# A change to a kernel

A Trainium2 kernel in Tile. Each change is traced through the code before it is run; then its result is given, and at the end why.

## The inputs

From the reference program:

~~~python
D_MODEL = 1024
BATCH = 1
SEQ = 512
DEPTH = 1
GRID_W = 64
CTX_LEN = 256
MIX_W = D_MODEL
GDN_W = MIX_W // 2
GDN_DK = 128
GDN_DV = 128
GDN_HEADS = GDN_W // GDN_DV
SSM_W = MIX_W - GDN_W
SSM_HEADDIM = 64
SSM_HEADS = SSM_W // SSM_HEADDIM
SSM_GROUPS = 2
SSM_STATE = 128
SHORT_CONV = 3
CHUNK = 64
D_FF = ((8 * D_MODEL // 3 + 127) // 128) * 128
FFN_CONV = 3
EPS = 1e-6
GDN_SPLITS = (GDN_HEADS * GDN_DK, GDN_HEADS * GDN_DK, GDN_HEADS * GDN_DV, GDN_W, 2 * GDN_HEADS, 2 * GDN_HEADS)
SSM_SPLITS = (SSM_W, SSM_W, SSM_GROUPS * SSM_STATE, SSM_GROUPS * SSM_STATE, 2 * SSM_HEADS)
IN_DIM = sum(GDN_SPLITS) + sum(SSM_SPLITS)
GDN_CONV_CH = 2 * GDN_HEADS * GDN_DK + GDN_HEADS * GDN_DV
SSM_CONV_CH = SSM_W + 2 * SSM_GROUPS * SSM_STATE
DEPTH_2 = 2
Q_BLOCK = 128
N_A = DEPTH_2 // 2
N_B = DEPTH_2 - N_A
ALPHA = (2.0 * DEPTH_2) ** 0.25
BETA = (8.0 * DEPTH_2) ** -0.25
A_HEAD_DIM = 64
A_HEADS = D_MODEL // A_HEAD_DIM
LORA_W = 64
LORA_A = 64
LORA_G = 128
def setup_inputs(seed=0):
    out = dict(first_inputs(seed))
    for name, value in second_inputs(seed + 1).items():
        if name != "x":
            out[name + "_2"] = value
    return out
def setup_inputs(seed=0):
    import zlib
    import numpy as np
    out = dict(_drawn_inputs(seed))
    spreads = {}
    factors = {'ctx': 3.745,
     'c_ctx': 5.155,
     'b_ada': 3.844,
     'norm1_g': 2.746,
     'gdn_norm_g': 6.624,
     'ssm_conv_b': 7.277,
     'ssm_D': 35.432,
     'ssm_norm_g': 4.793,
     'norm2_g': 3.63,
     'ffn_conv_b': 8.0,
     'a_w1_2': 8.0,
     'a_w2_2': 8.0,
     'a_a0_2': 7.003,
     'a_k_k_2': 19.452,
     'a_k_a_2': 5.488,
     'a_lnx_g_2': 5.904,
     'a_lnx_b_2': 8.0,
     'b_subln_g_2': 5.179}
    for name, (base, spread) in spreads.items():
        noise = np.random.default_rng([zlib.crc32(name.encode()), seed]).standard_normal(out[name].shape)
        drawn = base * np.exp(spread * noise) if base else spread * noise
        out[name] = jnp.asarray(drawn.astype(out[name].dtype))
    for name, factor in factors.items():
        out[name] = (out[name] * factor).astype(out[name].dtype)
    return out
~~~

## The kernel

This version passes the check below. Parts that the changes do not touch are left out, as marked.

~~~python
import math
from contextlib import contextmanager
import numpy as np
import concourse.bass as bass
from concourse import mybir
F32 = mybir.dt.float32
F32R = mybir.dt.float32r
AF = mybir.ActivationFunctionType
ALU = mybir.AluOpType
AX = mybir.AxisListType
PSUM = bass.MemoryType.PSUM
DRAM = bass.MemoryType.DRAM
# ... lines 13 to 75 left out
def _pack(i):
# ... lines 77 to 98 left out
    a["w_ada"] = _wt(i["w_ada"][0])
# ... lines 100 to 115 left out
    vec = {
        "rowp": rowp, "c": _cm(i["c"][0]), "cc": _cm(i["c_ctx"]), "b_ada": _cm(i["b_ada"][0]),
# ... lines 118 to 132 left out
def weave(*streams):
    done, parked = {}, []
    heap = [(0.0, i, g) for i, g in enumerate(streams)]
    while heap:
        heap.sort(key=lambda e: e[:2])
        t, i, g = heap.pop(0)
        try:
            y = next(g)
        except StopIteration:
            continue
        if isinstance(y, str):
            done[y] = t
            heap.append((t, i, g))
# ... lines 146 to 148 left out
        elif isinstance(y, tuple):
            if all(n in done for n in y):
                heap.append((max([t] + [done[n] for n in y]), i, g))
            else:
                parked.append((t, i, g, y))
        else:
            heap.append((t + y, i, g))
    assert not parked, [e[3] for e in parked]
def schedule(cost, *streams):
# ... lines 158 to 161 left out
    while live or parked:
# ... lines 163 to 171 left out
        before = dict(cost)
        try:
            y = next(g)
# ... lines 175 to 180 left out
        if isinstance(y, str):
            done.add(y)
            live.append((end, i, g))
        elif isinstance(y, tuple):
            parked.append((end, i, g, lambda y=y: all(n in done for n in y)))
        elif callable(y):
            parked.append((end, i, g, y))
        elif y is not None:
            live.append((end + y, i, g))
class Net:
    PERM = {"x": 8, "acc": 1, "s1": 1, "wr": 2, "wl": 2, "wh": 2, "small": 6, "vn": 4, "st": 10,
# ... lines 192 to 199 left out
    def phase(self, banks=None, **bufs):
        self.n += 1
        kw = {"bufs": 1, "reuse_waits": "tile"}
        with self.tc.tile_pool(name=f"phase{self.n}", **kw) as p:
            self.pools.append((p, bufs))
            if banks:
                assert sum(banks.values()) <= 8
                with self.tc.tile_pool(name=f"banks{self.n}", space=PSUM, **kw) as self.ps:
                    self.banks = banks
                    yield
            else:
                yield
            self.pools.pop()
    def tile(self, tag, shape=(128, L), dt=F32):
        self.n += 1
        pool, bufs = next((p, b[tag]) for p, b in reversed(self.pools) if tag in b)
        return pool.tile(list(shape), dt, tag=tag, name=f"{tag}_{self.n}", bufs=bufs)
    def keep(self, name, shape, dt=F32):
        self.n += 1
        return self.pk.tile(list(shape), dt, tag=name, name=f"{name}_{self.n}", bufs=1)
    def scratch(self, name, shape, bufs=1):
        self.n += 1
        return self.pd.tile(list(shape), F32, tag=name, name=f"{name}_{self.n}", bufs=bufs)
    def bank(self, tag="mm"):
        self.n += 1
        return self.ps.tile([128, 512], F32, tag=tag, name=f"{tag}_{self.n}", bufs=self.banks[tag])
    def C(self, k, lo=0, hi=None):
        o, w = self.coff[k]
        return self.cst[:, o + lo:o + (w if hi is None else hi)]
    def V(self, k, lo=0, n=None):
        o, w = self.voff[k]
        return self.vec[:, o + lo:o + (w if n is None else lo + n)]
    def show(self, name, ap):
        if name in self.dbg:
            self.nc.sync.dma_start(self.dbg[name], ap)
# ... lines 235 to 239 left out
    def mm(self, out, l, r, **kw):
        full = l.dtype == F32R and r.shape[-1] >= 256
        self.spend("pe", out, 0.0, 2400.0 if full else 600.0 if l.shape[-1] > 64 else 790.0)
        self.last_mm = self.nc.tensor.matmul(out, l, r, **kw).ins
# ... lines 244 to 255 left out
    def tt(self, out, a, b, op):
        self.spend("dve", out, 0.06, 960.0)
        self.nc.vector.tensor_tensor(out, a, b, op=op)
# ... lines 259 to 269 left out
    def unit(self, src, kt=8, tags=("wh", "wl")):
# ... lines 271 to 287 left out
    def mm3(self, ps, wh, wl, ah, al, first, last):
        mm = self.mm
        mm(ps, wh, ah, start=first, stop=False)
        mm(ps, wh, al, start=False, stop=False)
        mm(ps, wl, ah, start=False, stop=last)
    def gemm(self, ps, w, acts, kt=8):
# ... lines 294 to 296 left out
    def acts_of(self, k):
        if k == len(self.acts):
            self.acts.append((self.tile("a", dt=F32R), self.tile("a", dt=F32R)))
# ... lines 300 to 304 left out
    def last_gemms(self, srcs, acts, add, stats, prepare, tags, following=()):
        self.acts, us, kt = [], [], len(acts)
        for i, t in enumerate(TOKENS):
            for m in range(8):
                if i == 0:
                    us.append(self.unit(srcs[m], kt, tags[m]))
# ... lines 311 to 318 left out
    def first_gemms(self, srcs, prepare, ready, banks=None):
        us = self.units + [self.unit(w, tags=("wh", "wl") if i < 2 else ("wx", "wx"))
                           for i, w in enumerate(srcs) if i >= len(self.units)]
        self.units = []
        ps = [self.bank(b) for b in banks or ["mm"] * len(srcs)]
# ... lines 324 to 342 left out
    def add_square(self, acc, x, first, n=L):
        if first:
            self.act(acc, x, AF.Square)
        else:
            s = self.tile("se", (128, n))
            self.act(s, x, AF.Square)
            self.tt(acc, acc, s, ALU.add)
    def rstd_of(self, acc, n=L):
        ps = self.bank("l2")[:, :n]
        self.mm(ps, self.C("ones"), acc, start=True, stop=True)
        r = self.tile("lt", (128, n))
        self.act(r, ps, AF.Ln, scale=1.0 / 1024, bias=self.C("val", 0, 1))
        self.act(r, r, AF.Exp, scale=-0.5)
        return r
    def rms_stats(self, t):
        ps, acc = self.bank("l2")[:, t], self.acc[:, t]
        self.mm(ps, self.C("ones"), acc, start=True, stop=True)
        self.act(acc, ps, AF.Ln, scale=1.0 / 1024, bias=self.C("val", 0, 1))
# ... lines 361 to 363 left out
        if m == 0 and t.start == 0:
            self.acc = self.tile("acc")
        self.add_square(self.acc[:, t], x, m == 0, 256)
    def silu_gate(self, out, x, n=L):
        e = self.tile("se", (128, n))
        self.act(e, x, AF.Exp, scale=-1.0)
        self.sigmoid_tail(e)
        self.tt(out, x, e, ALU.mult)
    def sigmoid_tail(self, e):
        self.ts(e, e, 1.0, ALU.add, 1e19, ALU.min)
        self.act(e, e, AF.Ln)
        self.act(e, e, AF.Exp, scale=-1.0)
    def run(self):
        tc, nc = self.tc, self.nc
        nc.scalar.preload_act_table_set("natural_log_exp_and_others")
        with tc.tile_pool(name="perm", bufs=1) as self.pk, \
                tc.tile_pool(name="dscratch", bufs=1, space=DRAM) as self.pd:
            self.pools = [(self.pk, self.PERM)]
            self.setup()
            for f in (self.block1, self.ffn, self.rwkv, self.mlp0, self.attention, self.mlp1):
                f()
                if self.stop == f.__name__:
                    return
    def setup(self):
        nc = self.nc
        self.vec = self.keep("vec", self.a["vec"].shape)
        nc.sync.dma_start(self.vec, self.a["vec"])
        self.cst = self.keep("cst", self.a["cst"].shape)
        nc.scalar.dma_start(self.cst, self.a["cst"])
        self.selr = self.keep("selr", [128, 64], F32R)
        self.round(self.selr, self.C("sel"))
    def conditions(self):
        e = self.tile("small", (128, 16))
        self.act(e[:, 0:8], self.V("c"), AF.Exp, scale=-1.0)
        self.act(e[:, 8:16], self.V("cc"), AF.Exp, scale=-1.0)
        self.ts(e, e, 1.0, ALU.add)
        self.recip(e, e)
        self.cs = self.keep("csilu", (128, 8, 2))
        self.tt(self.cs[:, :, 0], self.V("c"), e[:, 0:8], ALU.mult)
        self.tt(self.cs[:, :, 1], self.V("cc"), e[:, 8:16], ALU.mult)
    def norm1(self):
        nc = self.nc
        self.mod, modc = self.keep("mod", (128, 48)), self.keep("modc", (128, 16))
        gx, gc = self.tile("small", (128, 8)), self.tile("small", (128, 8))
        sc, sx = self.tile("acc", (128, LC)), self.tile("s1")
        cn, xn = [], []
        for k in range(4):
            t = self.tile("sA", (128, 2, LC))
            nc.scalar.dma_start(t, self.a["ctxT"][k * 256:(k + 1) * 256, :].rearrange("(a p) t -> p a t", p=128))
            cn += [t[:, 0], t[:, 1]]
        for k in range(KT):
            xn.append(self.tile("x"))
            nc.scalar.dma_start(xn[k], self.a["xT"][k * 128:(k + 1) * 128, :])
        for k in range(KT):
            self.add_square(sc, cn[k], k == 0, LC)
        for k in range(KT):
            self.add_square(sx, xn[k], k == 0, L)
        rc, rx = self.rstd_of(sc, LC), self.rstd_of(sx, L)
        tags = (["pq"] * 2 + ["ps", "a"]) * 8
        self.hc, self.hx = [], []
        for q in range(4):
            two = slice(2 * q, 2 * q + 2)
            ps = self.bank("pA")[:, 0:8].rearrange("p (i m t) -> p i m t", i=2, t=2)
            for m in range(2):
                for i in range(2):
                    for half in range(2):
                        w = self.tile(tags.pop(0), (128, 4, 128))
                        nc.sync.dma_start(w, self.a["w_ada"][8 * i + 2 * q + m, :, 4 * half:4 * half + 4])
                        for k in range(4):
                            self.mm(ps[:, i, m], w[:, k], self.cs[:, 4 * half + k], start=half + k == 0, stop=half + k == 4)
            for mod, g, t in ((modc, gc, 1), (self.mod, gx, 0)):
                mv = mod[:, 0:16].rearrange("p (i m) -> p i m", i=2)[:, :, two]
                self.tt(mv, ps[:, :, :, t], self.V("b_ada", 0, 16).rearrange("p (i m) -> p i m", i=2)[:, :, two], ALU.add)
                self.stt(g[:, two], mv[:, 1], 1.0, self.V("n1")[:, two], ALU.add, ALU.mult)
            for k in (2 * q, 2 * q + 1):
                t = self.tile("hc", (128, 2, LC), F32R)
                self.hc.append((t[:, 0], t[:, 1]))
                self.hx.append((self.tile("a", dt=F32R), self.tile("a", dt=F32R)))
                for v, g, r, mod, (hi, lo) in ((cn[k], gc, rc, modc, self.hc[k]), (xn[k], gx, rx, self.mod, self.hx[k])):
                    self.stt(v, v, g[:, k:k + 1], r, ALU.mult, ALU.mult)
# ... lines 444 to 469 stand in the diff
        nc = self.nc
        self.conditions()
        self.norm1()
        self.P, self.rows, self.pair, self.G = {}, {}, {}, {}
        self.S, self.mix = {}, []
        def run(g):
            for _ in g:
                pass
        def proj(*names):
            for n in names:
                self.project(n.rstrip('0123456789'), int(n[-1]) if n[-1].isdigit() else 0)
# ... lines 481 to 495 stand in the diff
        def so(): run(self.ssd_out(self.H))
        proj("small")
        rs("c", LC)
        rs("x", L)
        proj("k0", "v0", "k1", "v1")
# ... lines 501 to 516 stand in the diff
        self.ssd_gate()
    def projections(self):
        order = [("small", 0)]
        for h in range(4):
            order += [("k", h), ("v", h)]
        order += [("xs", i) for i in range(4)] + [("B", i) for i in range(2)]
        order += [("zg", i) for i in range(4)] + [("zs", i) for i in range(4)] + [("C", 0), ("C", 1)] + [("q", i) for i in range(4)]
        for nm, i in order:
            self.project(nm, i)
            yield 5.2 if nm in ("q", "C", "zg", "zs") else 7.7
            yield f"{nm}{i}"
    def gdn_c(self):
        for h in (0, 2):
            yield ("rowsc", f"v{h + 1}")
            yield from self.gdn_prep("c", (h, h + 1), "sA", "pA")
            yield from self.gdn_chain("c", (h, h + 1), "sA", "pA")
            yield f"Sc{h}"
    def gdn_x(self, h0):
        tag, bk = (("sA", "pA"), ("a", "mm"))[h0]
        yield ("rowsx", "Sc2", "q3")
        yield 30.0 * h0
        for h in (h0, h0 + 2):
            yield from self.gdn_prep("x", (h,), tag, bk)
            yield from self.gdn_chain("x", (h,), tag, bk)
    def ssd(self):
        yield ("rowsc", "B1", "Sc0")
        yield from self.ssd_states("c", LC, None)
        yield ("rowsx", "q3", "ada2")
        yield from self.ssd_states("x", L, self.H)
        yield from self.ssd_out(self.H)
    COLS = {"small": 0, "k": 1, "v": 5, "q": 9, "xs": 13, "B": 17, "C": 19, "zg": 21, "zs": 25}
    def project(self, nm, i):
        w = self.unit(self.a["w_in"][self.COLS[nm] + i])
        for which, acts, n in (("c", self.hc, LC), ("x", self.hx, L)):
            if which == "c" and nm in ("q", "C", "zg", "zs"):
                continue
            ps = self.bank()[:, :n]
            self.gemm(ps, w, acts)
            if nm == "small":
                o = self.tile("sA", (64, n))
                self.act(o, ps[:64], AF.Identity, scale=self.C("sgn")[:64], bias=self.V("rowp", 1, 1)[:64])
            elif nm in ("zg", "zs"):
                o = self.tile("ct")
                self.silu_gate(o, ps, n)
                self.P[which, nm, i] = self.scratch("spz", (128, n), 8)
                self.nc.sync.dma_start(self.P[which, nm, i], o)
                continue
            else:
                if which == "c":
                    if i % 2 == 0:
# ... lines 567 to 573 stand in the diff
                    self.conv3(t, ps, [self.V("gcw", 12 * y + j, 1) for y in range(3)], None, n)
                else:
                    j = {"xs": 0, "B": 4, "C": 6}[nm] + i
                    self.conv3(t, ps, [self.V("scw", 8 * y + j, 1) for y in range(3)], self.V("scb", j, 1), n)
                self.silu_gate(o, t, n)
                if nm in ("q", "k"):
                    self.l2norm(o, n, 128.0 ** -0.5 if nm == "q" else 1.0)
            self.P[which, nm, i] = o
            self.show(f"{which}_{nm}{i}", o)
    def conv3(self, t, ps, w, b, n):
        if b is None:
            self.act(t, ps, AF.Copy, scale=w[1])
        else:
            self.act(t, ps, AF.Identity, scale=w[1], bias=b)
        self.stt(t[:, 1:n], ps[:, 0:n - 1], w[0], t[:, 1:n], ALU.mult, ALU.add)
        self.stt(t[:, 0:n - 1], ps[:, 1:n], w[2], t[:, 0:n - 1], ALU.mult, ALU.add)
    def l2norm(self, o, n, scale):
        t = self.tile("lt", (128, n))
        self.act(t, o, AF.Square)
        ps = self.bank("l2")[:, :n]
        self.mm(ps, self.C("ones"), t, start=True, stop=True)
        self.act(t, ps, AF.Ln, bias=self.C("val", 0, 1))
        self.act(t, t, AF.Exp, scale=-0.5)
        self.stt(o, o, scale, t, ALU.mult, ALU.mult)
    def row_scalars(self, which, n):
        nc = self.nc
        yield ("small0",)
        y = self.P[which, "small", 0]
        t, sp, val, gcum = (self.tile("sA", (64, n)) for _ in range(4))
        coef = self.tile("small", (128, 1))
        self.act(coef, self.V("rowp", 0, 1), AF.Exp)
        self.ts(coef, coef, -1.0, ALU.mult)
        self.stt(t, y, -1.0, y, ALU.mult, ALU.min)
        self.act(t, t, AF.Exp)
        self.act(t, t, AF.Ln, bias=1.0)
        self.stt(sp, y, 0.0, t, ALU.max, ALU.add)
        self.ts(val, sp, coef[:64], ALU.mult)
        self.ts(t, sp, 1e-19, ALU.max)
        self.act(t, t, AF.Ln)
        yield 5.0
        rm = self.tile("sA", (64, n))
        self.copy(rm.rearrange("p (b i) -> p b i", i=128),
                              self.C("rmask")[0:64].unsqueeze(1).to_broadcast([64, n // 128, 128]))
        nc.vector.tensor_tensor_scan(gcum[0:32], rm[0:32], val[0:32], 0.0, ALU.mult, ALU.add)
        nc.vector.tensor_tensor_scan(gcum[32:64, ::-1], rm[32:64, ::-1], val[32:64, ::-1], 0.0, ALU.mult, ALU.add)
        yield 3.0
        ra, rb = self.tile("sA", (128, n)), self.tile("sA", (128, n))
        self.copy(ra[0:64], gcum)
        self.ts(y, val, self.C("mb")[:64], ALU.mult)
        self.stt(ra[64:128], t, self.C("md")[:64], y, ALU.mult, ALU.add)
        for off, cs in ((0, 64), (64, 128)):
            for d in range(2):
                g = gcum[32 * d:32 * d + 32].rearrange("p (c i) -> p c i", i=cs)
                last = g[:, :, cs - 1:cs] if d == 0 else g[:, :, 0:1]
                o = rb[off + 32 * d:off + 32 * d + 32].rearrange("p (c i) -> p c i", i=cs)
                self.tt(o, last.to_broadcast([32, n // cs, cs]), g, ALU.subtract)
        yield 4.0
        nb = n // 128
        tk = self.tile("AB", (128, nb, 2, 128))
        for b in range(0, nb, 2):
            pst = self.bank("pA")
            for bb in (b, b + 1):
                for v, src in enumerate((ra, rb)):
                    o = ((bb - b) * 2 + v) * 128
                    self.tr(pst[:, o:o + 128], src[:, bb * 128:(bb + 1) * 128], self.C("ident"))
            self.act(tk[:, b:b + 2].rearrange("p a b c -> p (a b c)"), pst, AF.Copy)
        rh = self.keep("rh" + which, (128, n), F32R)
        self.round(rh[0:64], gcum)
        self.tt(rh[64:128], gcum, rh[0:64].bitcast(F32), ALU.subtract)
        v = tk.rearrange("p b v (h d r) -> p v h d r b", h=2, d=2)
        gb, ke, kd, sb, xd = (self.keep(nm + which, (128, 2, h, nb)) for nm, h in
                              (("gbias", 4), ("kesc", 4), ("kdsc", 4), ("sbias", 8), ("xsc", 8)))
        for d in range(2):
            self.tt(gb[:, d], v[:, 0, 1, d, 4:8], v[:, 0, 0, d, 0:4], ALU.subtract)
            self.tt(kd[:, d], v[:, 0, 1, d, 4:8], v[:, 1, 0, d, 0:4], ALU.add)
            self.tt(sb[:, d], v[:, 0, 1, d, 8:16], v[:, 0, 0, d, 8:16], ALU.subtract)
            self.tt(xd[:, d], v[:, 0, 1, d, 8:16], v[:, 1, 1, d, 8:16], ALU.add)
            self.act(ke[:, d], v[:, 0, 0, d, 0:4], AF.Exp)
        self.act(kd, kd, AF.Exp)
        self.act(xd, xd, AF.Exp)
# ... lines 654 to 659 left out
    def inverse(self, src, masks, dirs, tag, bk, out=None, rows=("AB", "AB")):
# ... lines 661 to 665 left out
        D, off = (self.tile(tag, (128, nb, 64)) for _ in range(2))
        self.tt(D, src, mask(masks[0]), ALU.mult)
        comp, U16, pr = (self.tile("small", (128, nb, 16)) for _ in range(3))
        nc.vector.tensor_reduce(comp, D.rearrange("p b (r i) -> p b i r", r=4), AX.X, ALU.add)
        AB = self.broadcast_rows(flat(comp), rows)
# ... lines 671 to 673 left out
        for j in range(15):
            for lo, hi, d in dirs:
# ... lines 676 to 678 left out
                self.tt(o, AB(jj)[:, lo:hi, a:z], U16[:, lo:hi, jj:jj + 1].to_broadcast([128, hi - lo, z - a]), ALU.mult)
# ... lines 680 to 686 left out
        def prod(l, r):
            ps = self.bank(bk)
# ... lines 689 to 694 left out
        ps = prod(lambda b, s: off[s, b], T)
        FT = [self.tile(tag, (128, 4, 2, 64)) for _ in range(2)]
# ... lines 697 to 714 left out
    def broadcast_rows(self, comp, tags):
# ... lines 716 to 719 left out
        AB = [self.tile(tag, (128, n, 128)) for tag in tags]
        for i, t in enumerate(AB):
            nc.sync.dma_start(t.rearrange("p j b -> p (j b)"),
                              bass.AP(tensor=sd.tensor, offset=sd.offset + 128 * n * i, ap=[[2048, 8], [0, 16], [1, 128 * n]]))
        return lambda j: AB[j // n][:, j % n].rearrange("p (b i) -> p b i", i=16)
    def gdn_prep(self, which, heads, tag, bk):
# ... lines 726 to 733 left out
        mm, ident = self.mm, self.C("ident")
# ... lines 735 to 738 left out
        for src, dst in ((kT, ktok), (vT, vtok)):
            ps = self.bank(bk)
# ... lines 741 to 744 left out
        G = self.bank(bk)
# ... lines 746 to 756 left out
        for d in range(2):
            ps = self.bank(bk)
# ... lines 759 to 765 left out
            gl.append(g1)
# ... lines 767 to 772 left out
            if x:
# ... lines 774 to 776 left out
                wq = [self.tile(tag, (128, 2, 4, 64)) for _ in range(2)]
# ... lines 778 to 783 left out
            WQ.append(wq)
            yield 3.5
        UB = [self.tile(tag, (128, 4, 128)) for _ in range(2)]
        for t in UB:
            self.clear(t)
        yield from self.inverse(AT, ("m16", "nmo"), ((0, 4, 0), (4, 8, 1)), tag, bk, UB, ("x",) * 4 if tag == "a" else ("AB",) * 2)
# ... lines 790 to 796 left out
        for d in range(2):
            pw, pu = self.bank(bk), self.bank(bk)
# ... lines 799 to 808 left out
            ut.append(u1)
            kd.append(scaled("kd", d))
            yield 2.5
        self.G[which, h0] = (WQ, QK, kd, gl, ut)
    def gdn_chain(self, which, heads, tag, bk):
        nc, S = self.nc, self.S
        x, h0 = which == "x", heads[0]
        nbh = 4 // len(heads)
        mm = self.mm
        WQ, QK, kd, gl, ut = self.G.pop((which, h0))
        nch = 2 * nbh
        O = [self.tile(tag, (128, 4, 128)) for _ in range(2)] if x else None
        for step in range(nch):
            for i, h in enumerate(heads):
                for d in range(2):
# ... lines 824 to 827 left out
                    s0 = S.get((h, d))
                    ps = self.bank(bk)
# ... lines 830 to 840 left out
                    if not (x and step == nch - 1):
                        p2 = ps[:, 128:256]
                        mm(p2, kd[d][W, b, :], vn[W], start=True, stop=True)
                        s1 = self.tile("S", (128, 128))
# ... lines 845 to 848 left out
                        S[h, d] = s1
# ... lines 850 to 855 left out
        else:
            for h in heads:
                self.show(f"S{h}0", S[h, 0])
                self.show(f"S{h}1", S[h, 1])
    def gdn_gate(self, h):
        nc = self.nc
        o = self.P["o", h]
        ms = self.tile("st", (128, 4))
        for b in range(4):
            sq = self.tile("vn", (128, 128))
            self.act(sq, o[:, b], AF.Square, accum_out=ms[:, b:b + 1])
        self.act(ms, ms, AF.Ln, scale=1.0 / 128, bias=self.C("val", 0, 1))
        self.act(ms, ms, AF.Exp, scale=-0.5)
        for b in range(4):
            self.act(o[:, b], o[:, b], AF.Copy, scale=ms[:, b:b + 1])
        ps = self.bank("l2")
        for b in range(4):
            self.tr(ps[:, b * 128:(b + 1) * 128], o[:, b, :], self.C("ident"))
        z = self.tile("ct")
        nc.sync.dma_start(z, self.P["x", "zg", h])
        self.stt(z, ps, self.V("gng"), z, ALU.mult, ALU.mult)
        self.show(f"mix{h}", z)
        self.mix.append(self.split(z, "sA"))
    def ssd_states(self, which, n, H0):
# ... lines 880 to 882 left out
        mm, ident = self.mm, self.C("ident")
        if x:
            xtok = [t[:, i] for t in (self.tile("wr", (128, 2, 512)) for _ in range(2)) for i in range(2)]
            bt = self.tile("wl", (128, 2, 2, 2, 128))
            btok = [bt[:, 0], bt[:, 1]]
            hs = [t[:, i] for t in (self.tile(w, (128, 2, 512)) for w in ("wh", "wh", "wl")) for i in range(2)]
        else:
            xtok = [self.tile("x", (128, 512)) for _ in range(nb)]
            btok = [self.tile("x", (128, 2, 2, 128))]
        for b in range(nb):
            ps = self.bank("l2")
# ... lines 894 to 897 left out
        for b in range(0, nb, 2):
            ps = self.bank("l2")
# ... lines 900 to 907 left out
        for d in range(2):
            for h in range(8):
                ps = self.bank("l2")[:, :n]
# ... lines 911 to 917 left out
        for d in range(2):
            Hd = None if H0 is None else H0[d]
            for step in range(nb):
# ... lines 921 to 925 left out
                xd = self.tile("lt")
                self.tt(hv(xd), hv(xtok[b]), R["xd"][:, d, :, b].unsqueeze(2).to_broadcast([128, 8, 64]), ALU.mult)
                ps = self.bank("l2")
                for g in range(2):
                    mm(ps[:, g * 256:(g + 1) * 256], btok[b // 2][:, b % 2, g, :], xd[:, g * 256:(g + 1) * 256], start=True, stop=True)
                Hn = hs.pop() if x else self.tile("Hc" if step == nb - 1 else "lt")
# ... lines 932 to 938 left out
            if not x:
                res[d] = Hd
                self.show(f"H{d}", Hd)
        self.H = res
    def ssd_out(self, H):
        nc = self.nc
        R = self.rows["x"]
        mm = self.mm
        CB = []
        for g in range(2):
            ps = self.bank("l2")
# ... lines 950 to 955 left out
            CB.append(cb)
        acc, self.Y = self.tile("acc"), []
        for t in range(4):
            g = t // 2
            py = self.bank("mm")
            for hh in range(2):
                h = 2 * t + hh
                E = []
                for d in range(2):
                    ps = self.bank("l2")
                    r = 32 * d + 8 + h
                    mm(ps, self.selr[:, r:r + 1].to_broadcast([128, 128]), R["rh"], start=True, stop=True)
                    e = self.tile("se", (128, 4, 128))
# ... lines 969 to 972 left out
                    E.append(e)
# ... lines 974 to 979 left out
            self.stt(y, self.P["x", "xs", t], self.V("sD", t, 1), py, ALU.mult, ALU.add)
            for d in range(2):
                pe = self.bank("l2")
# ... lines 983 to 986 left out
                e = self.tile("lt")
                self.act(e, pe, AF.Exp)
                po = self.bank("l2")
# ... lines 990 to 994 left out
            z = self.tile("ct")
# ... lines 996 to 998 left out
            self.Y.append(y)
            yield 3.0
        self.yacc = acc
    def ssd_gate(self):
        ps = self.bank("l2")
        self.mm(ps, self.C("ones"), self.yacc, start=True, stop=True)
        r = self.tile("lt")
        self.act(r, ps, AF.Ln, scale=1.0 / 512, bias=self.C("val", 0, 1))
        self.act(r, r, AF.Exp, scale=-0.5)
        for t in range(4):
            z = self.Y[t]
            self.stt(z, z, self.V("sng", t, 1), r, ALU.mult, ALU.mult)
            self.show(f"mix{4 + t}", z)
            self.mix.append(self.split(z, "sA"))
    def out_proj(self):
        self.x = []
        self.gs = self.keep("gs2", (128, 8))
        self.stt(self.gs, self.mod[:, 32:40], 1.0, self.V("n2"), ALU.add, ALU.mult)
        def add(m, t, ps):
            xin = self.tile("ct", (128, 256))
            self.nc.scalar.dma_start(xin, self.a["xT"][m * 128:(m + 1) * 128, t])
            if t.start == 0:
                self.x.append(self.tile("x"))
            self.stt(self.x[m][:, t], ps, self.mod[:, 16 + m:17 + m], xin, ALU.mult, ALU.add)
            self.add_rms(m, t)
            if t.start:
                self.show(f"x1_{m}", self.x[m])
        tags = [("wh", "wl")] * 2 + [("pq",) * 4] * 2 + [("hc",) * 4] * 2 + [("ps",) * 4, ("AB",) * 2]
        self.last_gemms(self.a["w_out"], self.mix, add, self.rms_stats, self.modulated, tags,
                        (self.a["w_gate"][0], self.a["w_up"][0]))
    def modulated(self, k, t):
        hi, lo = self.acts_of(k)
        sh = self.mod[:, 24 + k:25 + k]
        v = self.tile("ct", (128, 256))
# ... lines 1033 to 1035 left out
    def ffn(self):
        with self.phase({"mm": 7, "l2": 1}, h=32, ct=4, se=4, lt=1, wx=4):
            self.conv_glu()
    def conv_glu(self):
# ... lines 1040 to 1049 left out
        for f0, nf in ((0, 8), (8, 8), (16, 6)):
            hid = []
            for f in range(f0, f0 + nf):
                t = self.tile("ct")
# ... lines 1054 to 1056 left out
                hid.append(self.split(t, "h"))
            w = [down[m, :, f0:f0 + nf, :] for m in range(8)]
            def add(m, t, ps):
                x = self.x[m][:, t]
                self.stt(x, ps, self.mod[:, 40 + m:41 + m], x, ALU.mult, ALU.add)
# ... lines 1062 to 1068 left out
            else:
                tags = [("wh", "wl")] * 2 + [("wx", "wx")] * 2 + [("h",) * 4] * 4
                self.last_gemms(w, hid, add, self.rms_stats, self.final_norm, tags)
    def final_norm(self, k, t):
        x = self.x[k][:, t]
        self.stt(x, x, self.V("nf", k, 1), self.acc[:, t], ALU.mult, ALU.mult)
    def conv2d(self, t, ps, f):
        tv = t.rearrange("p (y x) -> p y x", x=64)
        pv = ps.rearrange("p (y x) -> p y x", x=64)
        w = lambda dy, dx: self.V("fcw", 22 * (3 * (dy + 1) + dx + 1) + f, 1)
        self.act(t, ps, AF.Identity, scale=w(0, 0), bias=self.V("fcb", f, 1))
# ... lines 1080 to 1094 left out
    def norm_stats(self, t):
        ones, mean, r = self.C("ones"), self.s1[:, t], self.acc[:, t]
        ps = self.bank("l2")
        p1, p2 = (ps[:, h] for h in TOKENS)
        self.mm(p1, ones, mean, start=True, stop=True)
        self.mm(p2, ones, r, start=True, stop=True)
# ... lines 1101 to 1106 left out
    def norm_apply(self, l, k, t):
# ... lines 1108 to 1110 left out
        self.act(x, x, AF.Identity, scale=self.V("lng", 8 * l + k, 1), bias=self.V("lnb", 8 * l + k, 1))
        if t.start:
            self.show(f"x{3 + l}_{k}", self.x[k])
# ... lines 1114 to 1118 left out
    def rwkv(self):
        self.rc = self.keep("rc", (128, 24))
        self.ts(self.rc[:, 0:8], self.V("w0"), -1.0, ALU.mult)
        self.ts(self.rc[:, 8:16], self.V("a0"), -1.0, ALU.mult)
        self.ts(self.rc[:, 16:24], self.V("k_a"), -1.0, ALU.mult, 1.0, ALU.add)
        self.xd = self.scratch("spx", (8, 128, 512))
        self.spill = {nm: self.scratch("sp" + nm, (8, 128, 512)) for nm in ("kk", "kp", "pc", "rate")}
        with self.phase(gh=2):
            with self.phase({"mm": 3, "d0": 2, "d1": 2}, lw=4, xx=3, b=16, lh=2, ct=2, se=1, d0=5, d1=5, w2=6, cm=1):
                self.time_projections()
            with self.phase({"mm": 2, "r0": 2, "r1": 2, "r2": 2}, r0=8, r1=8, r2=8, R0=4, R1=4, AB=4, w2=6, rr=4):
                self.time_mix()
        with self.phase({"mm": 6, "l2": 2}, o=2, se=3):
            self.finish_output()
    def time_projections(self):
        nc = self.nc
        maps = []
        for i, nm, parts in ((0, "w_l1", ((1, HALF[0]), (4, HALF[1]))), (1, "w_g1", ((5, slice(0, 128)),))):
            w, wm = self.tile("lw", (128, 8, 128)), self.tile("lw", (128, 8, 128))
            nc.sync.dma_start(w, self.a[nm][0])
            for m, c in parts:
                mu = self.V("mu", 8 * m, 8).unsqueeze(2).to_broadcast([128, 8, c.stop - c.start])
                self.tt(wm[:, :, c], w[:, :, c], mu, ALU.mult)
            maps.append((self.bank(f"d{i}"), w, wm))
        self.shift, self.kvr = {nm: [(self.tile("b", dt=F32R), self.tile("b", dt=F32R)) if nm == "k" else self.tile("a")
                                     for _ in range(8)] for nm in "kvr"}, {}
        for t in TOKENS:
            for k in range(8):
                if t.start:
                    self.final_norm(k, t)
                    nc.scalar.dma_start(self.xd[k], self.x[k])
                    self.show(f"xb_{k}", self.x[k])
# ... lines 1151 to 1159 left out
                for nm, m in (("k", 2), ("v", 3), ("r", 0)):
                    o = self.tile("ct", (128, 256)) if nm == "k" else self.shift[nm][k][:, t]
                    self.stt(o, d, self.V("mu", 8 * m + k, 1), x, ALU.mult, ALU.add)
# ... lines 1163 to 1166 left out
        hid, t = self.tile("ct"), self.tile("se")
        ps = maps[0][0]
# ... lines 1169 to 1173 left out
        t = self.tile("se")
# ... lines 1175 to 1197 left out
        ps = self.bank()
# ... lines 1199 to 1204 left out
    def decays_and_rates(self, i):
        nc, tag = self.nc, f"d{i}"
        for t in range(i, 8, 2):
# ... lines 1208 to 1213 left out
            sg, pc, rate, sq, kk = (self.tile(tag) for _ in range(5))
            self.act(sg, pd, AF.Exp, scale=-1.0, bias=self.rc[:, t:t + 1])
            self.act(sq, k, AF.Square, scale=self.V("k_k", t, 1))
# ... lines 1217 to 1230 left out
            self.stt(kk, k, self.V("k_k", t, 1), sq, ALU.mult, ALU.mult)
            nc.sync.dma_start(self.spill["kk"][t], kk)
            self.act(sq, rate, AF.Identity, scale=self.V("k_a", t, 1), bias=self.rc[:, 16 + t:17 + t])
# ... lines 1234 to 1244 left out
    def time_mix(self):
# ... lines 1246 to 1248 left out
        tags = (("r0", ["R0"] * 4, "r0"), ("r1", ["R1"] * 4, "r1"), ("r2", ["wh", "wl"] * 2, "r2"))
        def load(t, tag):
            o = []
            for nm in ("pc", "kk", "rate", "kp"):
                o.append(self.tile(tag))
                self.nc.sync.dma_start(o[-1], self.spill[nm][t])
            return o
        def run(g):
            for _ in g:
                pass
        ops = [load(t, tags[t][0]) for t in range(3)]
        for t in range(8):
            if t > 2:
                run(self.plain("v", t))
            run(self.plain("r", t))
            nxt = []
            def ahead():
                if t + 3 < 8:
                    ops.append(load(t + 3, tags[t % 3][0]))
            run(self.wkv_pair(t, *tags[t % 3], ops[t], ahead))
        run(self.heads_projections())
    def heads_projections(self):
        self.part = []
        for lo, hi in ((0, 4), (4, 7)):
            yield tuple(f"o{t}" for t in range(lo, hi))
            for m in range(8):
# ... lines 1275 to 1282 left out
                if lo == 0:
                    self.part.append(self.tile("a"))
# ... lines 1285 to 1288 left out
    def finish_output(self):
# ... lines 1290 to 1293 left out
        def product(m, t):
            ps = self.bank()[:, t]
            self.mm3(ps, hi[m], lo[m], o[0][:, t], o[1][:, t], True, True)
            if t.start == 0:
                self.x.append(self.tile("x"))
# ... lines 1299 to 1304 left out
    def wkv_pair(self, t, tag, tags2, bk, ops, ahead):
        nc, mm = self.nc, self.mm
# ... lines 1307 to 1315 left out
        def prod(to, l, r, ps=None):
            ps = ps or [self.bank(bk)] * 2
# ... lines 1318 to 1339 left out
        inv = self.inverse(prod(own, B, lambda c, h: A[:, c, h])[0], ("n16", "po"), ((0, 8, 0),), tag, bk)
        yield next(inv) - 3.0
# ... lines 1342 to 1344 left out
        ps = prod(far, v, lambda c, h: eye[h])
# ... lines 1346 to 1348 left out
        self.stt(sq, r, self.V("r_k", t, 1), kp, ALU.mult, ALU.mult)
        ps = self.bank(bk)
# ... lines 1351 to 1359 left out
        ps = prod(far, K, lambda c, h: A[:, c, h])
# ... lines 1361 to 1365 left out
        ps = prod(far, K, lambda c, h: R[:, c, h])
# ... lines 1367 to 1370 left out
        ps = [self.bank(bk) for _ in range(2)]
# ... lines 1372 to 1379 left out
        for c in range(8):
            ps = self.bank(bk)
# ... lines 1382 to 1421 left out
        ps = prod(own, Y.rearrange("p c i -> p (c i)"), lambda c, h: eye[h])[0]
        yo = self.tile(tag)
        self.act(yo, ps.rearrange("p c i -> p (c i)"), AF.Identity, scale=self.V("lxg", t, 1), bias=self.V("lxb", t, 1))
        self.tt(vb, vb, yo, ALU.add)
        ps = self.bank(bk)
# ... lines 1427 to 1430 left out
    def mlp(self, l, prepare, following=()):
        with self.phase({"mm": 6, "l2": 2}, h=32, ct=4, se=3, wx=6):
# ... lines 1433 to 1435 left out
            for g in range(4):
                hid = []
                for f in range(8 * g, 8 * g + 8):
# ... lines 1439 to 1444 left out
                    t = self.tile("ct")
# ... lines 1446 to 1450 left out
                    hid.append((hi, lo))
# ... lines 1452 to 1462 left out
                else:
                    tags = [("wh", "wl")] * 2 + [("wx", "wx")] * 3 + [("h",) * 4] * 3
# ... lines 1465 to 1474 left out
    def attention(self):
        with self.phase({"mm": 2, "pv": 2, "l2": 2, "at": 2}, oa=16, vt=8, kq=6, e=6, aT=3, AB=1, w2=2, ct=3, se=3, wx=4):
            self.attention_body()
    def attention_body(self):
        nc = self.nc
        mm, ident = self.mm, self.C("ident")
        bt = self.tile("AB", (32, 2, 640))
# ... lines 1482 to 1485 left out
        for i in range(2):
            ps = self.bank("l2")
# ... lines 1488 to 1495 left out
        self.ts(g1, self.V("slg"), 1.0 - LAMBDA_INIT, ALU.mult)
# ... lines 1497 to 1504 left out
        for t in range(8):
# ... lines 1506 to 1510 left out
            tmp = self.tile("ct")
# ... lines 1512 to 1517 left out
            vt.append(o)
        outs = []
        for t in range(8):
            if t % 4 == 0:
                bias = self.tile("AB", (128, 4, 512))
# ... lines 1523 to 1526 left out
            for w, sc in ((self.a["w_kv"][t], 1.0), (self.a["w_q"][t], 0.125)):
# ... lines 1528 to 1531 left out
                kq.append(o)
            outs.append(self.attend(t, kq[0], kq[1], bias[:, t % 4], vt[t], nlam, g1))
        outs = [self.split(o, "oa") for o in outs]
        self.x = []
        def add(m, t, ps):
            x = self.tile("ct", (128, 256))
            nc.scalar.dma_start(x, spill[m][:, t])
            if t.start == 0:
                self.x.append(self.tile("x"))
            self.stt(self.x[m][:, t], x, ALPHA, ps, ALU.mult, ALU.add)
            self.add_stats(m, t)
        tags = [("wh", "wl")] * 2 + [("wx", "wx")] * 2 + [("vt",) * 4] * 2 + [("kq",) * 4, ("e",) * 4]
# ... lines 1544 to 1559 left out
    def attend(self, t, k, q, bias, vt, nlam, g1):
        nc = self.nc
        mm, ident = self.mm, self.C("ident")
        po = self.bank("pv")
        for b in range(4):
            n = 128 * (b + 1)
            p, w = [], []
            for s in HALF:
                ps = self.bank("l2")
# ... lines 1569 to 1575 left out
                p.append(e)
                w.append(st)
# ... lines 1578 to 1588 left out
        ms = self.tile("st", (128, 4))
        for b in range(4):
            sq = self.tile("vn", (128, 128))
            self.act(sq, pv[:, b], AF.Square, accum_out=ms[:, b:b + 1])
        self.act(ms, ms, AF.Ln, scale=1.0 / 128, bias=self.C("val", 1, 2))
        self.act(ms, ms, AF.Exp, scale=-0.5)
        y = self.tile("ct", (128, 4, 128))
        self.tt(y, pv, ms.unsqueeze(2).to_broadcast([128, 4, 128]), ALU.mult)
        ps = self.bank("at")
# ... lines 1598 to 1600 left out
        self.act(o, ps, AF.Copy, scale=g1)
        return o
def kernel(**inputs):
# ... lines 1604 to 1610 left out
    with tile.TileContext(nc) as tc:
        Net(tc, a, out, coff, voff).run()
    r = run_bass_kernel_spmd(nc, [arrays], core_ids=[0])
    return np.ascontiguousarray(r.results[0]["out"].T)[None]
~~~

## The check

Each version is built for the chip and then run in the instruction-level simulator with its race detector on. The run must end, and the outputs must be finite and agree with the reference within bounds. A version can fail by a data race, a semaphore race, a deadlock, NaN or inf, wrong values, a read of memory that it has not written, or a refusal by the build. The simulator fills memory that was never written with NaN and refuses most reads of bytes that still belong to an earlier tile. Tile gives a tile its slot at its first write; tiles of one tag take their slots in the order in which the code first writes them, while other ready work may be reordered; a deadlock over slots is found when the kernel is built.

## Change 1, to the kernel above

~~~diff
--- before.py
+++ after.py
@@ -444,26 +444,17 @@
                     self.act(hi, v, bias=mod[:, k:k + 1])
                     self.stt(lo, v, mod[:, k:k + 1], hi.bitcast(F32), ALU.add, ALU.subtract)
         self.show("hx0", self.hx[0][0].bitcast(F32))
-    def ada2(self):
-        ws = []
-        def load(m):
-            w = self.tile(("wh", "wl")[m % 2], (128, 8, 128))
-            self.nc.sync.dma_start(w, self.a["w_ada"][m])
-            ws.append(w)
-        for m in range(16, 20):
-            load(m)
-        for m in range(16, 48):
-            ps = self.bank("l2")[:, 0:1]
-            with self.tc.issue_after(self.last_mm):
-                for k in range(8):
-                    self.nc.tensor.matmul(ps, ws[m - 16][:, k], self.cs[:, k, 0:1], start=k == 0, stop=k == 7)
-            self.tt(self.mod[:, m:m + 1], self.V("b_ada", m, 1), ps, ALU.add)
-            if m < 44:
-                load(m + 4)
-            yield
-        self.show("mod", self.mod)
+    def ada2(self, ms):
+        for m in ms:
+            for half in range(2):
+                w = self.tile("ad", (128, 4, 128))
+                self.nc.sync.dma_start(w, self.a["w_ada"][m, :, 4 * half:4 * half + 4])
+                ps = self.bank("l2")[:, 0:1]
+                for k in range(4):
+                    self.mm(ps, w[:, k], self.cs[:, 4 * half + k, 0:1], start=k == 0, stop=k == 3)
+                self.tt(self.mod[:, m:m + 1], (self.mod if half else self.V("b_ada"))[:, m:m + 1], ps, ALU.add)
     def block1(self):
-        with self.phase({"mm": 3, "l2": 2, "pA": 3}, sA=16, hc=8, pq=8, ps=6, ct=3, se=3, lt=3, AB=2, Hc=2, S=10):
+        with self.phase({"mm": 3, "l2": 2, "pA": 3}, sA=16, hc=8, pq=8, ps=6, ct=3, se=3, lt=2, ad=2, AB=2, Hc=2, S=10):
             self.mixers()
             self.out_proj()
     def mixers(self):
@@ -481,15 +472,12 @@
         def gc(h):
             run(self.gdn_prep("c", (h, h + 1), "sA", "pA"))
             run(self.gdn_chain("c", (h, h + 1), "sA", "pA"))
-        ada = self.ada2()
-        def gx(h, tag, bk, n=0):
-            i = 0
-            for g in (self.gdn_prep, self.gdn_chain):
-                for _ in g("x", (h,), tag, bk):
-                    i += n
-                    while i >= 8:
-                        next(ada, None)
-                        i -= 8
+        ada = iter(range(16, 48))
+        def ad(n):
+            self.ada2([next(ada) for _ in range(n)])
+        def gx(h, tag, bk):
+            run(self.gdn_prep("x", (h,), tag, bk))
+            run(self.gdn_chain("x", (h,), tag, bk))
         def rs(w, n): run(self.row_scalars(w, n))
         def sc(): run(self.ssd_states("c", LC, None))
         def sx(): run(self.ssd_states("x", L, self.H))
@@ -501,16 +489,18 @@
         gc(0)
         proj("k2", "v2", "k3", "v3")
         gc(2)
+        proj("q0")
+        gx(0, "sA", "pA")
         proj("xs0", "xs1", "xs2", "xs3", "B0", "B1")
         sc()
-        proj("q0", "q1", "q2", "q3")
-        gx(0, "sA", "pA")
-        proj("C0", "C1", "zg0", "zg1", "zg2", "zg3", "zs0", "zs1", "zs2", "zs3")
-        gx(1, "a", "mm", 4)
-        gx(2, "sA", "pA", 4)
-        gx(3, "a", "mm", 4)
-        run(ada)
+        proj("q2")
+        gx(2, "sA", "pA")
+        proj("q1", "q3", "C0", "C1", "zg0", "zg1", "zg2", "zg3", "zs0", "zs1", "zs2", "zs3")
+        gx(3, "sA", "pA")
+        ad(16)
+        gx(1, "a", "mm")
         sx()
+        ad(16)
         so()
         for h in range(4):
             self.gdn_gate(h)
@@ -567,7 +557,7 @@
                         self.pair[nm, i // 2] = self.tile("x", (128, 2, LC))
                     o = self.pair[nm, i // 2][:, i % 2]
                 else:
-                    o = self.tile({"k": "pq", "v": "pq", "q": "hc", "C": "hc"}.get(nm, "ps"))
+                    o = self.tile({"k": "pq", "v": "pq", "q": "x", "C": "hc"}.get(nm, "ps"))
                 t = self.tile("ct", (128, n))
                 if nm in ("q", "k", "v"):
                     j = {"q": 0, "k": 4, "v": 8}[nm] + i
~~~

### Trace

1. The diff, hunk by hunk.
 - `ada2` was a generator with weights in `wh`/`wl`, 8 products per column. It now takes a list, loads half weights into tag `ad`, runs 4 products per half into an `l2` bank, and adds into `self.mod`. `issue_after` goes.
 - The `block1` phase takes `lt` from 3 to 2 and adds `ad=2`.
 - `gx` loses its interleaving; `ad(n)` draws from `iter(range(16, 48))`.
 - The mixer order changes: gx(0) before xs/B, then sc, gx(2), the remaining projections, gx(3) now on `sA`/`pA`, ad(16), gx(1) on `a`/`mm`, sx, ad(16), so.
 - `project` puts x-side `q` in tag `x` (8 slots) instead of `hc`.

2. Arithmetic of `ada2`. For m=16, half 0: w = `w_ada[16, :, 0:4]`, shape (128,4,128), the slicing norm1 already uses. Products k=0..3 take `cs[:, 0..3, 0:1]`, start at k=0 and stop at k=3. `self.tt(self.mod[:, m:m + 1], (self.mod if half else self.V("b_ada"))[:, m:m + 1], ps, ALU.add)` writes b_ada[16] + half sum. Half 1 uses `cs[:, 4..7]` in a new group and adds mod[16] + ps. m=31 and m=47 run alike, and 47 is the last column of the (128,48) tile. The sum is bias plus all eight blocks, as before. Could half 1 read an unwritten `mod`? Half 0 wrote that same column in the statement before, so no.

3. Coverage of columns. `ad(16)` twice takes 16..31 and 32..47 from one iterator, with no StopIteration. Readers: `self.mod[:, 32:40]`, `16 + m`, `24 + k` in out_proj/modulated, and `40 + m` in the ffn. All follow the mixers, so every column has its writer first. Columns 0..15 still come from norm1.

4. Legality. `ps` is one fp32 column in a 2 KiB bank, and each group starts with `start=True` in its own bank tile, so no two groups share zeroing state; the Trainium skill's PSUM page describes that clearing as per bank and quadrant. VectorE has one PSUM input (`ps`) and one SBUF input, within that page's limit. In-place `mod` is a same-shape elementwise operation. The matmul operands are both fp32. No issue.

5. Removal of `issue_after(self.last_mm)`. That was a same-engine ordering edge, not data protection. The data dependencies w load → product → add → slot reuse all belong to tiles, and Tile generates those semaphores. Nothing unordered results.

6. Tag `ad` with 2 slots. m=16 half 0 takes one and half 1 the other. m=17 half 0 needs the first, released after its four products, which need only `cs` and an `l2` bank. The bank is released by the add. No cycle; m=47 is the same.

7. Tag `lt` with 2 slots. norm1 has `rc, rx = self.rstd_of(sc, LC), self.rstd_of(sx, L)`: both live to the end of norm1, exactly 2, with no third printed there. l2norm: one. `ssd_states("c")`, nb=2: step 0 has xd and Hn, 2 live; step 1 has a new xd in the slot of the first xd (its products are done), and Hn goes to `Hc`. Direction 1 starts with the old Hn released. For x, Hn comes from `hs`, so only xd. ssd_out has one `e` per direction printed. ssd_gate has one. Lines 911-917, 932-938 and 990-994 are not shown; on the printed lines the peak is 2, which fits.

8. Tag `x` with 8 slots. On the printed lines: eight `xn` tiles die in norm1. k01 and v01 pairs die in gc(0); k23 and v23 die in gc(2). q0: 1 live, dies in gx(0). xs pairs 2, B pair 1, xtok 2, btok 1: 6 live, released by sc. q2: 1, dies in gx(2). q1 and q3: 2. gx(3) on `sA` takes rows from `AB`, and q3 dies. gx(1) on `a` takes `("x",) * 4`: 4 + q1 = 5. out_proj then wants 8 and all are dead. Never above 8, and no release lies behind a later `x` tile.

9. Why not `hc` for q0? The eight `self.hc` tiles are still read by xs and B on the c side. With q in `x` that question vanishes. C0 and C1 take `hc` after B1, the last c projection; 2 of 8 slots. Closed.

10. Reads moved earlier. gx(0) now runs after gc(0), gc(2) and q0: k0, v0, row scalars for x and S[0,d] are all written. gx(2) needs k2, v2, q2 and S[2,d]; gx(3) and gx(1) have theirs. sc needs xs0-3 and B0-1, projected just before. sx uses `self.H` from sc; so() uses C and xs. S stays at 8 live or fewer plus one in transit, because each x chain only replaces its own states.

11. Tag `a` for gx(1): `hx` fills it until zs3, which precedes gx(1). Only one head now keeps its output there, fewer than before.

12. Tag `sA` with 16 slots. The chain allocates `O` in `tag`, and `gdn_gate` reads `P["o", h]` later. Formerly gx(2) ran with the output of head 0 held. Now gx(3) runs with the outputs of heads 0 and 2 held, so one slot fewer is available. Does gx(3) fit in 14? Printed: WQ 4, UB 2, D and off 2, FT 2, O 2, not all at once. ktok, vtok, QK, kd, ut and their tags lie in left-out lines, so the peak cannot be formed. The printed ones overlap to about 10 in the inverse, and about 6 plus QK/kd/ut in the chain. Nothing printed shows more than 14; this remains the open risk, and its failure would be a deadlock.

13. The gates: 3 outputs in `sA` plus the first split of 2, and each gate frees one output at most after taking 2. The end total of splits is 16 with the outputs gone, as before.

14. Space. Block1 in KiB: sA 16, hc 8, pq 8, ps 6, ct 3, se 3, lt 2, ad 2 = 48 tiles of 2 = 96; AB 2×4 = 8; Hc 4; S 5: 113. The attention phase, over the same permanent pool: oa 32, vt 16, kq 12, e 12, aT 6 (if 2 each), AB 8, ct 6, se 3, wx 16, `w2` 2 = 113. That phase is built in the passing version, so 113 fits beside the same permanent tiles on this estimate.

15. PSUM banks: 3+2+3 = 8, unchanged. `ada2` now takes two `l2` banks per column instead of one, each released by its own add; sx, the gates and l2norm take theirs in turn. wh/wl lose a user, and sx's two `wh` and two `wl` tiles fit as before.

16. Weighing. Data flow, columns, orders and `x`/`hc`/`lt`/`ad` slots close on printed lines. The riskiest new access is gx(3) in `sA` with two held outputs; printed tiles leave room. The riskiest new read, `self.mod` in half 1, is closed by half 0's write. The forecast is that the version passes, with a slot deadlock as the main alternative.

Verdict before the run: it passes the check (chance of passing: 69 in 100).

### Result

The version passed the check.

## Why change 1 passed

A near version read memory that it had not written, or went out of bounds:

~~~text
RuntimeError: Attempt to read data for sbuf tensor mod_7_81 (id: 11) accessed memory that's uninitialized
~~~

From that version to this one:

~~~diff
--- before.py
+++ after.py
@@ -445,24 +445,15 @@
                     self.stt(lo, v, mod[:, k:k + 1], hi.bitcast(F32), ALU.add, ALU.subtract)
         self.show("hx0", self.hx[0][0].bitcast(F32))
-    def ada2(self):
-        ws = []
-        def load(m):
-            w = self.tile(("wh", "wl")[m % 2], (128, 8, 128))
-            self.nc.sync.dma_start(w, self.a["w_ada"][m])
-            ws.append(w)
-        for m in range(16, 20):
-            load(m)
-        for m in range(16, 48):
-            ps = self.bank("l2")[:, 0:1]
-            with self.tc.issue_after(self.last_mm):
-                for k in range(8):
-                    self.nc.tensor.matmul(ps, ws[m - 16][:, k], self.cs[:, k, 0:1], start=k == 0, stop=k == 7)
-            self.tt(self.mod[:, m:m + 1], self.V("b_ada", m, 1), ps, ALU.add)
-            if m < 44:
-                load(m + 4)
-            yield
-        self.show("mod", self.mod)
+    def ada2(self, ms):
+        for m in ms:
+            for half in range(2):
+                w = self.tile("ad", (128, 4, 128))
+                self.nc.sync.dma_start(w, self.a["w_ada"][m, :, 4 * half:4 * half + 4])
+                ps = self.bank("l2")[:, 0:1]
+                for k in range(4):
+                    self.mm(ps, w[:, k], self.cs[:, 4 * half + k, 0:1], start=k == 0, stop=k == 3)
+                self.tt(self.mod[:, m:m + 1], (self.mod if half else self.V("b_ada"))[:, m:m + 1], ps, ALU.add)
     def block1(self):
-        with self.phase({"mm": 3, "l2": 2, "pA": 3}, sA=16, hc=8, pq=8, ps=6, ct=3, se=3, lt=3, AB=2, Hc=2, S=10):
+        with self.phase({"mm": 3, "l2": 2, "pA": 3}, sA=16, hc=8, pq=8, ps=6, ct=3, se=3, lt=2, ad=2, AB=2, Hc=2, S=10):
             self.mixers()
             self.out_proj()
@@ -482,13 +473,10 @@
             run(self.gdn_prep("c", (h, h + 1), "sA", "pA"))
             run(self.gdn_chain("c", (h, h + 1), "sA", "pA"))
-        ada = self.ada2()
-        def gx(h, tag, bk, n=0):
-            i = 0
-            for g in (self.gdn_prep, self.gdn_chain):
-                for _ in g("x", (h,), tag, bk):
-                    i += n
-                    while i >= 8:
-                        next(ada, None)
-                        i -= 8
+        ada = iter(range(16, 48))
+        def ad(n):
+            self.ada2([next(ada) for _ in range(n)])
+        def gx(h, tag, bk):
+            run(self.gdn_prep("x", (h,), tag, bk))
+            run(self.gdn_chain("x", (h,), tag, bk))
         def rs(w, n): run(self.row_scalars(w, n))
         def sc(): run(self.ssd_states("c", LC, None))
@@ -510,6 +498,8 @@
         proj("q1", "q3", "C0", "C1", "zg0", "zg1", "zg2", "zg3", "zs0", "zs1", "zs2", "zs3")
         gx(3, "sA", "pA")
+        ad(16)
         gx(1, "a", "mm")
         sx()
+        ad(16)
         so()
         for h in range(4):
~~~

The change could most easily have broken in who fills `self.mod`. norm1 writes only `mod[:, 0:16]`. Columns 16 to 47 come from `ada2` alone, and out_proj reads them in `self.mod[:, 32:40]` and `self.mod[:, 16 + m:17 + m]`.

What keeps it right is the pair of `ad(16)` calls drawing from `iter(range(16, 48))`. They take 16..31 and 32..47, both before `self.out_proj()`. In each column, half 0 writes bias plus its product before half 1 reads that column.

The near version kept `ada2` as a generator with `gx(h, tag, bk, n=0)`. Its calls, such as `gx(3, "sA", "pA")`, pass no n, so `i` stays 0, `while i >= 8` never holds and `next(ada, None)` is never reached. The lines also hold no `run(ada)`. The body never starts, so no product or add is traced for columns 16 to 47.

The message names `mod_7_81` as uninitialized. It does not name the reader; likely it is the `self.gs` instruction on `mod[:, 32:40]`. The rule, that a column needs a traced write before its first read, comes from the code and the message.

On a chip. No chip run of this version is shown, and a pass in the simulator leaves that open.

The trace in hindsight. The forecast was right. Step 3 decided it: it counts columns 16..47 and sets their readers after both calls.

Step 13 is false: "each gate frees one output at most after taking 2". In `gdn_gate` the last read of `o` is `self.tr(ps[:, b * 128:(b + 1) * 128], o[:, b, :], self.C("ident"))`, before `self.split(z, "sA")`. The output can be freed before the two tiles are taken, so the first gate goes from 3 outputs to 2 plus 2.

Step 12 rested on left-out lines for the `sA` peak and step 7 partly so for `lt`; the pass settles that no slot deadlock arises there. Step 14's total of 113 KiB recounts, but its comparison assumed tile sizes; the build settles the fit.

To carry over. When interleaved generator work is turned into explicit calls, check that something still drives it, and that the driven range covers every column before the first reader. A generator that is created but never advanced traces no instruction.
